# A change to a kernel

A Trainium2 kernel in raw Bass. Each change is traced through the code before it is run; then its result is given, and at the end why.

## The inputs

From the reference program:

~~~python
D_MODEL = 1024
BATCH = 1
SEQ = 256
DEPTH = 1
GRID_W = 64
CTX_LEN = 256
N_MIXERS = 2
A_HEADS = 4
A_DK = 128
A_DV = 256
N_DIR = 2
CHUNK = 64
D_FF = 2816
EPS = 1e-6
A_PROJ = 2 * A_HEADS * A_DK + A_HEADS * A_DV + D_MODEL + 2 * N_DIR * A_HEADS
N_A = sum(1 for i in range(DEPTH) if i % N_MIXERS == 0)
N_B = DEPTH - N_A
DEPTH_2 = 2
N_A_LAYERS = DEPTH_2 // 2
N_B_LAYERS = DEPTH_2 - N_A_LAYERS
N_SUBLAYERS = 3
GLA_HEADS = 4
GLA_DK = D_MODEL // 2 // GLA_HEADS
GLA_DV = D_MODEL // GLA_HEADS
GLA_GATE_RANK = 16
GLA_TAU = 16.0
GLA_CHUNK = 64
MLA_HEADS = 8
QK_NOPE = 128
QK_ROPE = 64
V_HEAD = 128
KV_LORA = 256
Q_LORA = 384
ROPE_THETA = 10000.0
Q_BLOCK = 128
MAX_POS_OFFSET = 1024
_drawn_inputs = setup_inputs
def setup_inputs(seed=0):
    out = dict(first_inputs(seed))
    for name, value in second_inputs(seed + 1).items():
        if name != "x":
            out[name + "_2"] = value
    return out
def setup_inputs(seed=0):
    import zlib
    import numpy as np
    out = dict(_drawn_inputs(seed))
    spreads = {}
    factors = {'g_ffn': 3.145,
     'a_head_gain': 5.197,
     'f_b_conv': 8.0,
     'kv_cond_b_2': 8.0,
     'mla_g_q_2': 3.983}
    for name, (base, spread) in spreads.items():
        noise = np.random.default_rng([zlib.crc32(name.encode()), seed]).standard_normal(out[name].shape)
        drawn = base * np.exp(spread * noise) if base else spread * noise
        out[name] = __import__('jax').numpy.asarray(drawn.astype(out[name].dtype))
    for name, factor in factors.items():
        out[name] = (out[name] * factor).astype(out[name].dtype)
    return out
~~~

## The kernel

This version passes the check below. Parts that the changes do not touch are left out, as marked.

~~~python
import concourse.bass as bass
from concourse import mybir
from contextlib import ExitStack
import numpy as np
D, SEQ, FF = 1024, 256, 2816
P = 128
DT = D // P
FT = FF // P
HEADS, DK, DV, CHUNK = 4, 128, 256, 64
MLA_HEADS, ROPE, Q_LORA = 8, 64, 384
EPS = 1e-6
TILES = 16
# ... lines 13 to 30 left out
STAGES = ["lstm", "f0", "f1", "gla", "f2", "f3", "mla", "f4"]
NEXT = dict(zip(STAGES, ["f0", "f1", "gla", "f2", "f3", "mla", "f4", None]))
# ... lines 33 to 54 left out
def build(nc, w_stream, m_stream, w_gup, xT, ctxT, c_cols, c_row, c2_row, cols_d, const_d,
# ... lines 56 to 60 left out
    with ctx:
# ... lines 62 to 339 left out
        for _name in ("x1", "ctx", "f0", "f1", "gla", "f2", "f3", "kv", "mla", "f4"):
            MODULATED[_name] = _n
            _n += 8 if _name in ("x1", "ctx") else 4 if _name == "kv" else 10
        def dve_modulate(dve, n, A, sh, stage, src, hi=hhi, lo=hlo):
# ... lines 344 to 357 left out
        def act_modulate(act, sh, stage, hi=hhi):
# ... lines 359 to 363 left out
        for _name in ("x1", "ctx", "lstm_y", "f0", "f1", "gla", "gla_y", "f2", "f3", "kv", "mla", "mla_y", "f4"):
# ... lines 365 to 379 left out
        PRE = {"f0": (24, 32, 2), "f1": (M_COND[0], M_COND[0] + 8, 3), "gla": (M_COND[0] + 24, M_COND[0] + 32, 4),
# ... lines 381 to 383 left out
        POST_COEF = {"f1": 10, "gla": 11, "f2": 12, "f3": 13, "mla": 14, "f4": 15}
# ... lines 385 to 388 left out
        OUT_LAST = {"lstm": C_LSTM + 16, "gla": C_GLA + 16, "mla": C_MLA_OUT + 3}
# ... lines 390 to 615 left out
        def mods(dve, n):
            for _ in range(n):
                dve_mod_unit(dve, units[0])
                units[0] += 1
        def dve_mod_bias(dve, a, b):
            dve.wait_ge(s_mused, b - FIRST_MODS)
            link(dve, nc.vector.tensor_tensor(mod[:, a:b], mod[:, a:b], cols[:, a:b], ALU.add))
# ... lines 623 to 626 left out
        def dve_gate_coef(dve, stage):
            if stage in PLAIN:
                a = 16 if stage == "lstm" else 40
                dve.wait_ge(s_mused, a + 8 - FIRST_MODS)
                nc.vector.tensor_tensor(mod[:, a:a + 8], mod[:, a:a + 8], cols[:, a:a + 8], ALU.add).then_inc(s_cgo, 1)
                return
            layer, sub, w = {"f1": (0, 0, 0.5), "gla": (0, 1, 1.0), "f2": (0, 2, 0.5),
                             "f3": (1, 0, 0.5), "mla": (1, 1, 1.0), "f4": (1, 2, 0.5)}[stage]
            a = M_COND[layer] + (3 * sub + 2) * DT
            nc.vector.scalar_tensor_tensor(out=coef[:, POST_COEF[stage]], in0=mod[:, a:a + DT], scalar=w,
                                           in1=ng(layer, sub, 1), op0=ALU.mult, op1=ALU.mult).then_inc(s_cgo, 1)
        def dve_pre_coef(dve, pre):
# ... lines 639 to 643 left out
            else:
                layer, sub = {"f1": (0, 0), "gla": (0, 1), "f2": (0, 2), "f3": (1, 0), "mla": (1, 1), "f4": (1, 2)}[pre]
# ... lines 646 to 699 left out
                    for k in range(DT):
                        ins = mm2(bank[up_pair(t) + m][:], c0 + t, m * DT + k, hh[:, k], k == 0)
                ins.then_inc(s_pe, 1)
            pe.wait_ge(s_add, ADDS * (f + 1) - 1)
            if f == 3:
                pe.wait_ge(s_h, U["kv"] + 4)
            last = FT // 2 - 2
            for d in range(last):
                pe.wait_ge(s_lo, c0 + FT + d + 1)
                if d == 2:
                    pe.wait_ge(s_prod, FT * (f + 1) - 2)
                    pe_gate_row(pe, name, (4, 5))
                if d == 3 and f == 0:
                    pe.wait_ge(s_prod, FT)
                    pe_row(pe, (6, 7), col("g_final", 0, 8), s_gft)
                pe.wait_ge(s_hid, FT * f + 2 * d + 2)
                pe_out_chunk(pe, c0 + FT + d, 2 * d, hid_hi, hid_lo, d == 0)
            pe.wait_ge(s_lo, c0 + FT + last + 2)
            pe.wait_ge(s_hid, FT * (f + 1))
            pre = NEXT[f"f{f}"]
            if f == 0:
                pe_out_last(pe, c0 + FT + last, 2 * last, hid_hi, hid_lo)
                pe_pre(pe, pre, 0)
            elif f < 4:
                pe_out_last(pe, c0 + FT + last, 2 * last, hid_hi, hid_lo, mid=lambda: pe_pre(pe, pre, 0, (0,)))
                pe_pre(pe, pre, 0, (1,))
            else:
                pe_out_last(pe, c0 + FT + last, 2 * last, hid_hi, hid_lo, mid=lambda: pe_turn_out(pe, 0))
                pe_turn_out(pe, 1)
        def conv_columns(t):
            return [cols[:, COL[n][0] + t:COL[n][0] + t + 1] for n in ("cw0", "cw1", "cw2", "cb")]
        def act_ffn(act, f, rows=lambda t: None, after=()):
            c0, after = C_FFN[f], dict(after)
            act_split(act, c0 + 2)
            act.wait_ge(s_fill, f + 1)
            nc.scalar.activation(TW[:, 0], bank[4][:], ACT.Copy).then_inc(s_ub, 1)
            if f == 3:
                for b in range(2):
                    act_scaled(act, "kv", 0, range(4 * b, 4 * b + 4))
            act_split(act, c0 + 3)
            act.wait_ge(s_pe, c0 + 2)
            nc.scalar.activation(TW[:, 1], bank[5][:], ACT.Copy).then_inc(s_ub, 1)
            if f == 3:
                for b in range(2):
                    act_scaled(act, "kv", 1, range(4 * b, 4 * b + 4))
            act_split(act, c0 + 4)
            if f == 0:
                act.wait_ge(s_c2, 16)
                nc.scalar.activation(cb2, cb2, ACT.Silu).then_inc(s_cb, 1)
            for t in range(FT):
                if t < 2:
                    act.wait_ge(s_ft, f + 1)
                    gate = up_bank(t)[:, 0:SEQ]
                else:
                    b, gate = up_pair(t), GU[:, t % 2, 0]
                    act.wait_ge(s_pe, c0 + t + 1)
                    if t >= 4:
                        act.wait_ge(s_prod, FT * f + t - 1)
                    nc.scalar.activation(GU[:, t % 2], banks[:, b:b + 2, SEQ:], ACT.Copy).then_inc(s_part, 1)
                    act_split(act, c0 + t + 3)
                    act.wait_ge(s_add, ADDS * f + t - 1)
                if f == 0:
                    w = conv_columns(t)
                    nc.scalar.activation(CG, gate, ACT.Identity, bias=w[3], scale=w[1]).then_inc(s_cstep, 1)
                    act.wait_ge(s_conv, t + 1)
                    gate = CG
                nc.scalar.activation(SG[:, t % 3], gate, ACT.Silu).then_inc(s_silu, 1)
                act.wait_ge(s_prod, FT * f + t + 1)
                nc.scalar.activation(hid_hi[:, t], T[:, t % 3], ACT.Copy).then_inc(s_hidhi, 1)
                rows(t)
            for d in range(FT // 2 - 1):
                act_split(act, c0 + FT + d + 3)
                if d == 2:
                    act_gate_row(act, f"f{f}", (4, 5))
                if d == 3 and f == 0:
                    act.wait_ge(s_gft, 1)
                    for h in range(2):
                        nc.scalar.activation(gfin[:, h * 512:(h + 1) * 512], bank[6 + h][:], ACT.Copy)\
                            .then_inc(s_gfin, 1)
                if d in after:
# ... lines 780 to 786 stand in the diff
                dve.wait_ge(s_hidhi, FT * f + t + 1)
                nc.vector.tensor_tensor(hid_lo[:, t], T[:, t % 3], hid_hi[:, t].bitcast(f32),
                                        ALU.subtract).then_inc(s_hid, 1)
            for t in range(FT):
                for c in (2, 3, 4) if t == 0 else () if t <= 2 else (t + 2,):
                    dve_split(dve, c0 + c)
                    if f == 3 and c < 4:
                        for b in range(2):
                            dve_kv_piece(dve, c - 2, b)
                if t < 2:
                    gate, value = up_bank(t)[:, 0:SEQ], up_bank(t)[:, SEQ:]
                else:
                    b, (gate, value) = up_pair(t), (GU[:, t % 2, m] for m in range(2))
                    dve.wait_ge(s_part, ADDS * f + t - 1)
                    nc.vector.tensor_tensor(GU[:, t % 2], GU[:, t % 2], banks[:, b:b + 2, 0:SEQ], ALU.add)\
                        .then_inc(s_add, 1)
                    mods(dve, min(UP_UNITS[f][t], 1))
                if f == 0:
                    w = conv_columns(t)
                    dve.wait_ge(s_cstep, 2 * t + 1)
                    if t >= 2:
                        dve.wait_ge(s_add, t - 1)
                    nc.vector.scalar_tensor_tensor(out=CG[:, 64:256], in0=gate[:, 0:192], scalar=w[0], in1=CG[:, 64:256],
                                                   op0=ALU.mult, op1=ALU.add).then_inc(s_cstep, 1)
                    dve.wait_ge(s_cstep, 2 * t + 2)
                    nc.vector.scalar_tensor_tensor(out=CG[:, 0:192], in0=gate[:, 64:256], scalar=w[2], in1=CG[:, 0:192],
                                                   op0=ALU.mult, op1=ALU.add).then_inc(s_conv, 1)
                if t:
                    rest(t - 1)
                dve.wait_ge(s_silu, FT * f + t + 1)
                if t == 0:
                    dve.wait_ge(s_h, U["kv"] + 4 if f == 3 else U[f"f{f}"] + 11)
                if FT * f + t > 2:
                    dve.wait_ge(s_hid, FT * f + t - 2)
                if t >= 2:
                    dve.wait_ge(s_add, ADDS * f + t - 1)
                nc.vector.tensor_tensor(T[:, t % 3], SG[:, t % 3], value, ALU.mult).then_inc(s_prod, 1)
                mods(dve, UP_UNITS[f][t] if t < 2 else max(UP_UNITS[f][t] - 1, 0))
                after_up(t)
            rest(FT - 1)
            for d in range(FT // 2):
                dve_split(dve, c0 + FT + d + 2)
                mods(dve, DOWN_UNITS[f][d])
                if d in after:
                    after[d]()
        s_in = [sem(f"inputs_loaded{j}") for j in range(8)]
        s_gup, s_c2 = sem("gla_gate_weights_loaded"), sem("second_c_loaded")
        s_out = sem("output_stored")
        s_bc = sem("decay_rows_broadcast")
        s_scol, s_c4h, s_c4 = sem("c_silu"), sem("c_rounded"), sem("c_split")
        s_mrow, s_mT, s_mm0 = sem("first_mods_rows"), sem("first_mods_columns"), sem("first_mods_read")
        s_xt, s_xc = sem("x_tokens_transposed"), sem("x_tokens_copied")
        s_cb = sem("c_rows_silu")
        s_eps = sem("eps_set")
        s_qk, s_vb = sem("qk_bank_read"), sem("v_bank_read")
        s_gr = sem("gates_read")
        s_ga, s_gd = sem("gate_exp_ln"), sem("gate_rows")
        s_uT, s_uc = sem("u_columns"), sem("u_columns_read")
        s_os, s_sg = sem("o_bank_read"), sem("o_sigmoid")
        s_s = sem("qk_scores")
        s_arg, s_e = sem("decay_exponents"), sem("decay_weights")
        s_p, s_num, s_rc = sem("weighted_scores"), sem("head_rows"), sem("denominators_inverted")
        s_y0, s_y1, s_yr = sem("first_direction_scaled"), sem("directions_added"), sem("head_rows_rstd")
        s_yn, s_yt = sem("head_rows_normalised"), sem("head_rows_turned")
        s_y = sem("gated_tile")
        EXPS = 6
        def row_bank(t, d):
            return bank[4 + 2 * t + d]
        def turned_bank(h):
            return bank[3 if h < HEADS - 1 else 4]
        def pe_lstm(pe):
            c = C_LSTM
            pe.wait_ge(s_c4, 1)
            for k in range(DT):
                if k == 4:
                    pe.wait_ge(s_in[6], 16)
                    pe_stat(pe, N_X1)
                pe.wait_ge(s_lo, k + 1)
                for g in range(4):
                    mm(bank[g][:], c4[:, k], w_hi(k, g * 512, (g + 1) * 512), k == 0)
# ... lines 867 to 1124 left out
        def dve_lstm(dve):
# ... lines 1126 to 1171 left out
            mods(dve, 2)
            for j in range(2):
# ... lines 1174 to 1180 left out
                mods(dve, 2)
# ... lines 1182 to 1193 left out
            mods(dve, 2)
            dve_split(dve, c + 7)
            mods(dve, 2)
# ... lines 1197 to 1200 left out
            mods(dve, 2)
# ... lines 1202 to 1209 left out
            mods(dve, 2)
# ... lines 1211 to 1213 left out
            mods(dve, 2)
# ... lines 1215 to 1244 left out
            def directions(h, t):
                u = 2 * h + t
                dve.wait_ge(s_y0, u + 1)
                nc.vector.scalar_tensor_tensor(out=YA[:, t], in0=row_bank(t, 1)[:, 0:DV], scalar=den[:, u, 1:2],
                                               in1=YA[:, t], op0=ALU.mult, op1=ALU.add).then_inc(s_y1, 1)
            def normalise(h, t):
                u = 2 * h + t
                dve.wait_ge(s_yr, u + 1)
                if h >= 2:
                    dve.wait_ge(s_yt, h - 1)
                nc.vector.tensor_scalar(YB[:, h % 2, t], YA[:, t], yr[:, u, 2:3], None, ALU.mult).then_inc(s_yn, 1)
            def gated(h):
                dve.wait_ge(s_yt, h + 1)
                dve.wait_ge(s_sg, 1)
                if h >= 2:
                    dve.wait_ge(s_h, U["lstm_y"] + 2 * h - 2)
                for v in range(2):
                    nc.vector.scalar_tensor_tensor(out=T[:, 2 * (h % 2) + v], in0=turned_bank(h)[:, v * SEQ:(v + 1) * SEQ],
                                                   scalar=col("gain", 2 * h + v), in1=OS[:, 2 * h + v],
                                                   op0=ALU.mult, op1=ALU.mult).then_inc(s_y, 1)
            def rest_head(h):
                for v in range(2):
                    j = 2 * h + v
                    dve.wait_ge(s_hhi, U["lstm_y"] + j + 1)
                    nc.vector.tensor_tensor(hlo[:, j], T[:, j % 4], hhi[:, j].bitcast(f32), ALU.subtract)\
                        .then_inc(s_h, 1)
            dve.wait_ge(s_in[5], 16)
            exponents(0)
            mods(dve, 2)
            dve_gate_coef(dve, "lstm")
            values_read(1)
            dve_split(dve, c + 11)
            weighted(0)
            mods(dve, 1)
            exponents(1)
            mods(dve, 1)
            weighted(1)
            invert(0, 0)
            directions(0, 0)
            invert(0, 1)
            directions(0, 1)
            dve_split(dve, c + 12)
            normalise(0, 0)
            normalise(0, 1)
            mods(dve, 1)
            exponents(2)
            mods(dve, 1)
            weighted(2)
            invert(1, 0)
            directions(1, 0)
            invert(1, 1)
            directions(1, 1)
            exponents(3)
            normalise(1, 0)
            normalise(1, 1)
            dve_split(dve, c + 13)
            mods(dve, 1)
            weighted(3)
            invert(2, 0)
            mods(dve, 1)
            directions(2, 0)
            invert(2, 1)
            directions(2, 1)
            gated(0)
            invert(3, 0)
            rest_head(0)
            gated(1)
            normalise(2, 0)
            normalise(2, 1)
            directions(3, 0)
            invert(3, 1)
            gated(2)
            directions(3, 1)
            rest_head(1)
            dve_split(dve, c + 14)
            normalise(3, 0)
            normalise(3, 1)
            rest_head(2)
            dve_split(dve, c + 15)
            gated(HEADS - 1)
# ... lines 1325 to 1331 stand in the diff
            dve_split(dve, c + 18)
        def pe_swiglu(pe, f):
            pe_ffn(pe, f)
        def act_swiglu(act, f):
            stage = f"f{f}"
            def rows(t):
                if f == 3 and t == 1:
                    act.dma_start(CG.bitcast(i32), pos_d.partition_broadcast(P)).then_inc(s_pos, 16)
# ... lines 1340 to 1353 stand in the diff
                    return
                bias(dve, f)
# ... lines 1356 to 1363 stand in the diff
            dve_ffn(dve, f, gates, after)
            dve_boundary(dve, stage)
        s_vf = sem("gla_first_values")
        s_gb, s_z, s_zr = sem("gla_bank_read"), sem("gate_products"), sem("gate_products_read")
        s_gln, s_gsc, s_gex = sem("gla_gate_ln"), sem("gla_gate_scan"), sem("gla_gate_exp")
        s_qkd, s_gvb, s_r = sem("gla_qk_decayed"), sem("gla_v_bank_read"), sem("gla_r_bank_read")
        s_att, s_attr, s_kut = sem("gla_scores"), sem("gla_scores_read"), sem("gla_keys_transposed_read")
        s_upd, s_st, s_o = sem("gla_updates"), sem("gla_states"), sem("gla_head_output")
        def upd(n):
            return bank[2 + n % 2][:, (n // 2) * DV:(n // 2 + 1) * DV]
        def gla_bank(h):
            return bank[(5, 6)[h % 2]]
        def pe_gla(pe):
            c = C_GLA
            pe.wait_ge(s_lo, c + 2)
            for t in range(2):
                for k in range(DT):
                    pe.wait_ge(s_h, second_ready("gla", k) if t else first_ready("gla", k))
                    ins = mm3w(bank[4 + t][:], c + k // 4, (k % 4) * 512, tok(hhi, k, t), tok(hlo, k, t), k == 0)
                    if t and k % 4 == 3:
                        ins.then_inc(s_pe, 1)
                    if t == 0 and k == DT - 2:
                        pe_pre(pe, "gla", 1)
                if t == 0:
                    ins.then_inc(s_vf, 1)
            pe.wait_ge(s_lo, c + 3)
            for k in range(DT):
                ins = mm3(bank[6][:, 0:SEQ], c + 2, k, hhi[:, k], hlo[:, k], k == 0)
            ins.then_inc(s_pe, 1)
            pe_pair(pe, c + 3, 7)
            pe.wait_ge(s_gb, 1)
            pe.wait_ge(s_gvb, 2)
            pe.wait_ge(s_gup, 16)
            for h in range(HEADS):
                ins = mm(bank[4 + h // 2][:, (h % 2) * SEQ:(h % 2 + 1) * SEQ], wgu[:, h * DK:(h + 1) * DK], glow[:],
                         h % 2 == 0)
            ins.then_inc(s_z, 1)
            pe_pair(pe, c + 4, 6)
            pe.wait_ge(s_gb, 2)
            pe_pair(pe, c + 5, 7)
            pe.wait_ge(s_zr, 2)
            pe_pair(pe, c + 6, 4)
            his = [lambda k, t=t: tok(hhi, k, t) for t in range(2)]
            los = [lambda k, t=t: tok(hlo, k, t) for t in range(2)]
            for j in range(2):
                pe_wide(pe, c + 7 + j, 4 * j, [bank[2][:], bank[3][:]], his, los)
            def gate(j):
                if j >= 2:
                    pe.wait_ge(s_r, j - 1)
                pe_pair(pe, c + 9 + j, (6, 4)[j % 2])
            def scores(h):
                if h:
                    pe.wait_ge(s_attr, h)
                    pe.wait_ge(s_kut, h)
                for t in range(2):
                    tt = slice(t * P, (t + 1) * P)
                    mm(bank[0][:, tt], GK[:, h, tt], GQ[:, h, tt], t == 0)
                for t in range(2):
                    tt = slice(t * P, (t + 1) * P)
                    ins = nc.tensor.transpose(bank[1][:, tt], GKU[:, h, tt], ident)
                ins.then_inc(s_att, 1)
            def updates(h):
                pe.wait_ge(s_kut, h + 1)
                if h:
                    pe.wait_ge(s_st, 3 * h)
                for n in range(3):
                    half = slice(64 * (n % 2), 64 * (n % 2) + 64)
                    ins = mm(upd(n), kut[h % 2][half, n // 2], GV[half, n // 2, h * DV:(h + 1) * DV], n < 2)
                ins.then_inc(s_upd, 1)
            def output(h):
                pe.wait_ge(s_attr, h + 1)
                pe.wait_ge(s_st, 3 * h + 3)
                if h >= 2:
                    pe.wait_ge(s_y, 2 * HEADS + 2 * h - 2)
                o = gla_bank(h)
                for v in range(2):
                    for t in range(2):
                        mm(o[:, v * SEQ + t * P:v * SEQ + (t + 1) * P],
                           GV[:, t, h * DV + v * P:h * DV + (v + 1) * P], att[h % 2][:, t], v == 0 and t == 0)
                    for n in range(1, 4):
# ... lines 1444 to 1478 left out
            pe_gate_row(pe, "gla", (4, 5))
# ... lines 1480 to 1482 left out
        def act_gla(act):
# ... lines 1484 to 1546 left out
            act_gate_row(act, "gla", (4, 5))
            act_split(act, c + 18)
            act_boundary(act, "gla")
        def dve_gla(dve):
            c = C_GLA
            dve_gate_coef(dve, "gla")
            for j in range(2, 4):
                dve_split(dve, c + j)
            def read(j):
# ... lines 1556 to 1564 left out
                if j:
                    mods(dve, 1)
# ... lines 1567 to 1587 left out
            mods(dve, 1)
# ... lines 1589 to 1591 left out
            mods(dve, 1)
# ... lines 1593 to 1629 left out
            mods(dve, 1)
            states(0)
            dve_split(dve, c + 12)
            mods(dve, 1)
            masked(1)
            dve_split(dve, c + 13)
            mods(dve, 1)
# ... lines 1637 to 1645 left out
            mods(dve, 2)
# ... lines 1647 to 1649 left out
            mods(dve, 1)
            for j in range(17, 19):
                dve_split(dve, c + j)
            bias(dve, "gla")
            dve_pre_coef(dve, "f2")
            dve_boundary(dve, "gla")
# ... lines 1656 to 1764 left out
        def dve_kv(dve):
# ... lines 1766 to 1768 left out
            dve_gate_coef(dve, "mla")
# ... lines 1770 to 1885 left out
        def dve_mla(dve):
# ... lines 1887 to 1923 left out
            mods(dve, 2)
            for j in range(2, 6):
                dve_split(dve, c + j)
                mods(dve, 1)
# ... lines 1928 to 2127 left out
~~~

## The check

Each version is built for the chip and then run in the instruction-level simulator with its race detector on. The run must end, and the outputs must be finite and agree with the reference within bounds. A version can fail by a data race, a semaphore race, a deadlock, NaN or inf, wrong values, a read of memory that it has not written, or a refusal by the build. The simulator fills memory that was never written with NaN and refuses most reads of bytes that still belong to an earlier tile.

## Change 1, to the kernel above

~~~diff
--- before.py
+++ after.py
@@ -780,7 +780,7 @@
                     after[d]()
         UP_UNITS = [[2, 1, 1, 0, 1] + [1, 0, 1, 1, 0] * 3 + [1, 0], [2, 1] + [1] * 20, [2, 1] + [1] * 20,
                     [2, 1] + [1] * 20, [0] + [1] * 8 + [0] * 13]
-        DOWN_UNITS = [[2, 1, 2, 1, 2, 1, 2, 2, 2, 0, 0]] + [[2, 1, 2, 1, 2, 1, 2, 1, 1, 0, 0]] * 3 + [[0] * 11]
+        DOWN_UNITS = [[1] * 9 + [0, 0]] + [[2] * 7 + [1, 1, 0, 0]] * 3 + [[0] * 11]
         def dve_ffn(dve, f, after_up=lambda t: None, after=()):
             c0, after = C_FFN[f], dict(after)
             def rest(t):
@@ -1325,7 +1325,6 @@
             mods(dve, 1)
             rest_head(HEADS - 1)
             dve_split(dve, c + 16)
-            mods(dve, 3)
             dve_mod_bias(dve, 24, 40)
             dve_pre_coef(dve, "f0")
             dve_split(dve, c + 17)
@@ -1340,14 +1339,14 @@
             act_ffn(act, f, rows, {7: lambda: act_cos_sin(act)} if f == 3 else ())
             act_boundary(act, stage)
         def bias(dve, stage):
-            a, b = {0: (48, 72), 1: (72, 96), "gla": (96, 120), 2: (120, 152), 3: (160, 184), 4: (184, 200)}[stage]
+            a, b = {0: (48, 64), 1: (72, 96), "gla": (96, 112), 2: (120, 152), 3: (160, 184), 4: (184, 200)}[stage]
             dve_mod_bias(dve, a, b)
         def dve_swiglu(dve, f):
             stage = f"f{f}"
             def gates(t):
-                if (f, t) in ((0, 4), (3, 4), (4, 9)):
+                if (f, t) in ((0, 9), (1, 9), (2, 9), (3, 4), (4, 9)):
                     if f:
-                        dve_mod_bias(dve, *((152, 160) if f == 3 else (200, 208)))
+                        dve_mod_bias(dve, *{1: (64, 72), 2: (112, 120), 3: (152, 160), 4: (200, 208)}[f])
                     dve_gate_coef(dve, stage)
             def coefs():
                 if f == 4:
@@ -1356,8 +1355,6 @@
                 dve_pre_coef(dve, NEXT[stage])
                 if f == 2:
                     dve_pre_coef(dve, "kv")
-            if f in (1, 2):
-                dve_gate_coef(dve, stage)
             after = {FT // 2 - 2: coefs}
             if f == 3:
                 after.update({0: lambda: dve_angles(dve, 0), 1: lambda: dve_angles(dve, 1)})
~~~

### Trace

1. Hunks in order.
 - `DOWN_UNITS`: f0 row sums 15 to 9, f1 to f3 rows 13 to 16; touches `units[0]`, `s_mused`.
 - LSTM tail: `mods(dve, 3)` removed before `dve_mod_bias(dve, 24, 40)`.
 - `bias`: f0 to (48, 64), gla to (96, 112), columns of `mod`.
 - `gates`: f0 from t=4 to t=9; f1 and f2 added at t=9, with biases (64, 72) and (112, 120); `coef`, `s_cgo`.
 - The call of `dve_gate_coef` ahead of `dve_ffn` for f1 and f2 is removed.

2. Column layout. f1 takes its gate from `M_COND[layer] + (3 * sub + 2) * DT`. The f0 stage biases 48 upward for `PRE["f1"]`, which reads from `M_COND[0]`, so `M_COND[0]` is consistent with 48. f1 has 48..64 plus gate 64..72; gla has 72..88 plus gate 88..96; f2 has 96..112 plus gate 112..120. Bias (152, 160) for f3's gate gives `M_COND[1]` = 136, leaving 120..136 for kv. The definitions are left out; these values fit every printed range.

3. Is a column biased twice or never? The new ranges are 48..64, 64..72, 72..96, 96..112, 112..120, 120..152, 152..160, 160..184, 184..200, 200..208. They tile without gap. f0's `coefs` needs 48..64 for f1. gla's gate, read at the top of `dve_gla`, is inside f1's (72, 96). Closed.

4. LSTM count, in units. Printed calls: 2, then 2×2 in the `j` loop, then 2+2+2+2+2, giving 16; after `exponents(0)` 18; six single calls give 24; the one before `rest_head(HEADS - 1)` gives 25. The old tail reached 28. `FIRST_MODS` is left out; 16 fits 208 columns and the two first groups of eight. Then `dve.wait_ge(s_mused, b - FIRST_MODS)` with b=40 needs 24, and 25 suffices. Does the removed call starve it? No, by one unit. Lstm's own gate needs 8 and has 18.

5. f0. `UP_UNITS[0]` at t=0..4 is 2,1,1,0,1 = 5, t=5..9 is 1,0,1,1,0 = 3, all 22 sum to 15. For t≥2 the split `min(..., 1)` plus `max(... - 1, 0)` preserves the sum. `after_up(t)` follows the units. At t=9 the count is 25+8 = 33, and `a + 8 - FIRST_MODS` with a=40 is 32. At the old t=4 it would have been only 30, a deadlock, but the call moved. After up: 40. Down at d=8: 49. `coefs` at d=9 needs 64-16 = 48. Closed by one unit; the old bound 72 would have needed 56, but it was narrowed.

6. f1. At t=9: 49+2+1+8 = 60; bias (64, 72) needs 56. After up 72, after down 88; (72, 96) needs 80. The bias goes through `link`, before the `scalar_tensor_tensor` that reads the columns. The body of `link` is left out.

7. gla. Plain calls give 1+1+1+1+1+2+1 = 8, plus r from the `if j:` call whose trips are left out. bias(112) needs 96; 88+8+r ≥ 96 even with r=0. For r: f4's t=9 bias needs 192, and old total was 28+30+36+8+r+36+36+6+8 = 188+r, so the passing code requires r ≥ 4. The new total is 25+24+39+8+r+39+39+6+8 = 188+r, equal.

8. f2 with r=4 starts at 100. At t=9: 111 against 104. After down: 139; (120, 152) needs 136. f3 at t=4: 139+2+1+3 = 145 against 144 for (152, 160). End of f3: 178 against 168, same as before. f4: eight units by t=8, as before. Closed.

9. `s_cgo` order stays lstm, f0, f1, gla, f2, f3, mla, f4. Can PE's gate row precede the later `dve_gate_coef`? The printed reader is `pe_gate_row(pe, name, (4, 5))` at d=2, after `pe.wait_ge(s_prod, FT * (f + 1) - 2)`, so the products through t=19 exist; DVE issued the t=9 coefficient earlier, and `s_cgo` is there to order it. The DVE loop up to t=9 waits on no down chunk, so no cycle appears. The semaphore wait inside is left out. The Trainium skill says a same-engine write followed by a scalar read needs a semaphore; here the increment rides on the producing instruction.

10. Stream order. Units now lag by 3 after lstm, 9 after f0, 6 after f1 and gla, 3 after f2, 0 after f3. The loads that feed `dve_mod_unit` are left out, so a queue shared with weight chunks cannot be checked. `cb2` is silu'd in f0 under `s_cb`; a unit moved later needs it no earlier.

11. Every printed threshold is met, several by exactly one unit, with the ranges narrowed to match the reduced counts. The riskiest accesses are f0's bias with 49 against 48 and f3's gate with 145 against 144, both closed by `dve.wait_ge(s_mused, b - FIRST_MODS)`. The remaining risk is a deadlock in the unseen load order. The forecast is a pass.

Verdict before the run: it passes the check (chance of passing: 82 in 100).

### Result

The version passed the check. It also gave the right result on a Trainium2 chip.

## Why change 1 passed

A near version deadlocked:

~~~text
DeadlockException: Deadlock detected!
simulate(): machine quiescent with 12 timeline(s) still parked — deadlock:
  Core 0: DVE waits for an instruction of its own.
  Core 0: DVE is stuck at I-11122 (TensorTensor, kernel.py:631): mod_used (Sem111) is 30 and must be >= 32. DVE I-11128 (TensorScalarPtr, kernel.py:613) would add 1, but comes 3 instructions after this wait, on the same engine; 161 more instructions would add to it.
[cut]
~~~

From that version to this one:

~~~diff
--- before.py
+++ after.py
@@ -1345,5 +1345,5 @@
             stage = f"f{f}"
             def gates(t):
-                if (f, t) in ((0, 4), (1, 9), (2, 9), (3, 4), (4, 9)):
+                if (f, t) in ((0, 9), (1, 9), (2, 9), (3, 4), (4, 9)):
                     if f:
                         dve_mod_bias(dve, *{1: (64, 72), 2: (112, 120), 3: (152, 160), 4: (200, 208)}[f])
~~~

The easiest place to break is a DVE wait on `s_mused` for units that the same queue issues only later. The code decides it: `dve_gate_coef` waits for `a + 8 - FIRST_MODS`, and every `mods` call that supplies the count sits on that in-order DVE stream. No other engine can make up a shortfall.

The LSTM stage now ends at 25 units. At f0's t=4 the row `[2, 1, 1, 0, 1]` gives 30. The near version, with `(0, 4)` in `gates`, stops there: `mod_used` is 30 and must be >= 32, and I-11128, which would add 1, stands behind the wait on DVE. In this version `(0, 9)` moves the call to 33 units against 32.

The later waits hold too. After f0 there are 49 units, against 48 for `0: (48, 64)`. f1's t=9 has 60 against 56, and its end 88 against 80. gla ends at 100 against 96. f2 has 111 against 104, then 139 against 136. f3 has 145 against 144, and f4's t=9 has 192 against 192. The split ranges still cover each column once. The passing chip run agrees with this count.

The trace in hindsight. The forecast was right. Step 5 decided it: it gave 30 units at the old t=4 against 32, called that a deadlock, and found 33 at t=9. The message prints the same 30 and 32, which also confirms the inferred `FIRST_MODS` of 16 and the LSTM total of 25 in step 4. Its 161 further adds plus I-11128 bring 30 to 192, which fits step 7's `188+r` with r=4.

Steps 4, 7 and 8 rested on the left-out `FIRST_MODS` and `if j:` trips, step 2 on `M_COND`, step 6 on the body of `link`, step 9 on `pe_gate_row`, step 10 on the unit loads. The pass settles the doubt about a load-order deadlock for this version.

To carry over. When work units are moved between stages of one in-order queue, recount the running total at every wait on their counter, including waits inside the loop, and move or narrow each wait that the new total no longer reaches.
